# A change to a kernel

A Trainium2 kernel in raw Bass. Each change is traced through the code before it is run; then its result is given, and at the end why.

## The inputs

From the reference program:

~~~python
D_MODEL = 1024
BATCH = 1
SEQ = 1024
DEPTH = 1
N_MIXERS = 2
RMS_EPS = 1e-6
DN_HEAD_DIM = 128
DN_HEADS = D_MODEL // DN_HEAD_DIM
DN_WIDTH = DN_HEADS * DN_HEAD_DIM
DN_CONV = 4
DN_CHUNK = 64
DN_IN = 4 * DN_WIDTH + 2 * DN_HEADS
SWA_HEAD_DIM = 64
SWA_HEADS = D_MODEL // SWA_HEAD_DIM
SWA_KV_HEADS = SWA_HEADS // 8
SWA_GROUP = SWA_HEADS // SWA_KV_HEADS
SWA_QKV = (SWA_HEADS + 2 * SWA_KV_HEADS) * SWA_HEAD_DIM
WINDOW = 128
SWA_BLOCK = WINDOW
NUM_BUCKETS = 32
MAX_DISTANCE = 128
D_FF = 4 * D_MODEL
N_DN_LAYERS = (DEPTH + N_MIXERS - 1) // N_MIXERS
N_SWA_LAYERS = DEPTH // N_MIXERS
CTX_LEN = 256
GRID_W = 64
ATT_HEADS = 8
ATT_KV_HEADS = 2
ATT_GROUP = ATT_HEADS // ATT_KV_HEADS
ATT_HEAD_DIM = 64
ATT_WIDTH = ATT_HEADS * ATT_HEAD_DIM
ATT_KV_WIDTH = ATT_KV_HEADS * ATT_HEAD_DIM
AXIS_DIM = ATT_HEAD_DIM // 2
ROPE_THETA = 10000.0
Q_BLOCK = 128
HG_HEADS = 4
HG_HEAD_DIM = 128
HG_WIDTH = HG_HEADS * HG_HEAD_DIM
MIX_WIDTH = ATT_WIDTH + HG_WIDTH
CHUNK = 64
def setup_inputs(seed=0):
    out = dict(first_inputs(seed))
    for name, value in second_inputs(seed + 1).items():
        if name != "x":
            out[name + "_2"] = value
    return out
def setup_inputs(seed=0):
    import zlib
    import numpy as np
    out = dict(_drawn_inputs(seed))
    spreads = {}
    factors = {'norm_mix': 2.803,
     'norm_mlp': 3.233,
     'norm_final': 2.931,
     'dn_norm_w': 4.665,
     'ctx_2': 8.0,
     'c_ctx_2': 4.302,
     'b_mod_2': 2.704,
     'g_norm1_2': 8.0,
     'g_q_2': 8.0,
     'g_k_2': 8.0,
     'lb_raw_2': 8.0,
     'g_hg_2': 8.0,
     'g_norm2_2': 8.0,
     'g_final_2': 2.732}
    for name, (base, spread) in spreads.items():
        noise = np.random.default_rng([zlib.crc32(name.encode()), seed]).standard_normal(out[name].shape)
        drawn = base * np.exp(spread * noise) if base else spread * noise
        out[name] = __import__('jax').numpy.asarray(drawn.astype(out[name].dtype))
    for name, factor in factors.items():
        out[name] = (out[name] * factor).astype(out[name].dtype)
    return out
~~~

## The kernel

This version passes the check below. Parts that the changes do not touch are left out, as marked.

~~~python
from contextlib import ExitStack
import numpy as np
import concourse.bass as bass
import concourse.mybir as mybir
F32 = mybir.dt.float32
F32R = mybir.dt.float32r
U32 = mybir.dt.uint32
ALU = mybir.AluOpType
ACT = mybir.ActivationFunctionType
AX = mybir.AxisListType
D = 1024
T = 1024
# ... lines 13 to 22 left out
def _par(name, n, at=[0]):
# ... lines 24 to 30 left out
CON = {"ident": 0, "bd64": 128, "triu": 256, "sel": 384, "later": 512, "rot": 640}
# ... lines 32 to 46 left out
    def at(self, *event):
        return self.sem, self.step if self.known is None else self.known[event]
# ... lines 49 to 53 left out
def rows(e, ps, cols, ident):
    n = cols.shape[1]
    for b in range(n):
        last = e.transpose(ps[:, 128 * b:128 * b + 128], cols[:, b:b + 1].broadcast_to([128, 128]), ident)
    return last
def col_sums(e, ps, sq, ones, first, stop, n=8):
    for b in range(n):
        last = e.matmul(ps[:, 128 * b:128 * b + 128], sq[:, 128 * b:128 * b + 128], ones,
# ... lines 62 to 165 left out
        for _ in range(n):
# ... lines 167 to 169 left out
        for _ in range(n):
# ... lines 171 to 212 left out
        for _ in range(n):
# ... lines 214 to 229 left out
        while free is not None and free not in side.done:
# ... lines 231 to 339 left out
class Kernel:
# ... lines 341 to 352 left out
        at, n = PAR[name]
        return self.params[:, at:at + n]
    def con(self, name, n=128):
        return self.con_t[:, CON[name]:CON[name] + n]
    def put(self, at, shape, dt=F32):
# ... lines 358 to 389 left out
    def memory(self):
# ... lines 391 to 394 left out
        self.con_t = top([128, NCON])
# ... lines 396 to 403 left out
        self.ps = self.ctx.enter_context(self.nc.psum_tensor("ps", [128, 4096], F32))[:, :]
        self.psl = [self.ps[:, 1024 * i:1024 * i + 1024] for i in range(4)]
# ... lines 406 to 500 left out
        self.aq, self.at, self.gs, self.mm2 = four("qkv"), four("attend"), four("gla"), four("mlp2")
# ... lines 502 to 519 left out
    def act_roots(self, e, A):
        e.wait_ge(*A.last())
        e.activation(self.st[:, 24:25], self.con("eps", 1), ACT.Sqrt).then_inc(*A.up())
# ... lines 523 to 539 left out
    def gemm_piece(self, e, ps, j, k, part, hi, lo, w0=0, first=True, last=True):
        a, b = blk(self.whi[j % SPL][:, w0:w0 + 1024], k), blk(self.wlo[j % SPL][:, w0:w0 + 1024], k)
        for i, (w, h) in ((0, (a, hi)), (1, (a, lo)), (2, (b, hi))):
            if (i == 2) == (part == 1):
                for half in range(2):
                    c = slice(512 * half, 512 * half + 512)
                    ins = e.matmul(ps[:, c], w, h[:, k, c], start=first and k == 0 and i == 0,
                                   stop=last and k == KT - 1 and i == 2)
        return ins
    def sp_start(self, e):
# ... lines 550 to 556 left out
        e.dma_start(self.con_t, self.a["con"]).then_inc(*self.const.up())
# ... lines 558 to 561 left out
    def pe_start(self, e):
        P, A, V, G = self.n1
        S = self.psl[3]
        for k in range(KT + 1):
            if k == KT - 1:
                e.wait_ge(*self.const.at())
                e.wait_ge(*G.at("acc", KT - 2))
                col_sums(e, self.psl[2], self.d_acc, self.con("ones"), True, False)
                e.wait_ge(*A.at("sq", KT - 1))
                col_sums(e, self.psl[2], self.d_sq[1], self.con("ones"), False, True).then_inc(*P.up("cs"))
# ... lines 572 to 586 left out
            if k == KT:
                e.wait_ge(*V.at("rc"))
                rows(e, self.psl[2], self.st[:, 0:8], self.con("ident")).then_inc(*P.up("rw"))
# ... lines 590 to 599 left out
    def pe_first(self, e):
        P, A, V, G = self.dn
        S = self.psl[3]
        ident = self.con("ident")
        flat = lambda ap: ap.rearrange("p a b -> p (a b)")
        e.wait_ge(*A.at("bt"))
        for b in range(8):
            ins = e.transpose(S[:, 768 + 32 * b:800 + 32 * b], blk(self.d["x0"][0:32], b), ident[0:32, 0:32])
        ins.then_inc(*P.up("gtr"))
        for k in range(KT + 1):
# ... lines 610 to 621 left out
            if k == 3:
                e.wait_ge(*V.at("g4"))
                e.matmul(S[:, 512:576], self.con("triu"), flat(self.g1), start=True, stop=True).then_inc(*P.up("gc"))
            if k == 4:
                e.wait_ge(*V.at("gcum"))
                e.matmul(S[:, 0:64], self.con("sel"), flat(self.gcum), start=True, stop=True).then_inc(*P.up("gs"))
                e.transpose(S[0:64, 640:768], flat(self.gcum), ident).then_inc(*P.up("gr"))
    def act_start(self, e):
        P, A, V, G = self.n1
# ... lines 631 to 654 left out
        P, A, V, G = self.dn
        S = self.psl[3]
# ... lines 657 to 702 left out
        P, A, V, G = self.n1
# ... lines 704 to 722 left out
    def dve_first(self, e):
        P, A, V, G = self.dn
        S, gt = self.psl[3], self.d_gt
# ... lines 726 to 786 left out
        e.tensor_tensor(d3, d3, self.each(self.con("later")), ALU.add).then_inc(*V.up("dd"))
# ... lines 788 to 791 left out
        P, A, V, G = self.n1
# ... lines 793 to 804 left out
        P, A, V, G = self.dn
# ... lines 806 to 842 left out
        P, A, V, G = self.dn
# ... lines 844 to 865 left out
    def pe_delta_half(self, e, h, f, side):
        P, A, V, G = self.dn
        hs = slice(512 * f, 512 * f + 512)
# ... lines 869 to 871 left out
        d, ident = self.d, self.con("ident")
# ... lines 873 to 878 left out
        for n in ns:
            ins = e.transpose(blk(D1, n), blk(k, n), ident)
# ... lines 881 to 894 left out
        for n in ns:
            ins = e.transpose(blk(D1, n), blk(v, n), ident)
# ... lines 897 to 899 left out
        for n in ns:
            ins = e.transpose(blk(D0, n), blk(q, n), ident)
# ... lines 902 to 906 left out
        banks = [D0[:, hs], D1[:, hs]]
        def turned(lv):
            for i, p in enumerate(two):
                ins = e.transpose(blk(banks[lv % 2], i), blk(d["xs"], p), ident)
# ... lines 911 to 913 left out
        for n in ns:
            ins = e.transpose(blk(D1, n), blk(x1, n), ident)
# ... lines 916 to 920 left out
        for lv in range(1, 7):
# ... lines 922 to 939 left out
            else:
                e.wait_ge(*V.at("x0", h, lv, f))
                for n in ns:
                    ins = e.transpose(blk(D0, n), blk(x0, n), ident)
# ... lines 944 to 951 left out
    def pe_delta_rest(self, e, h, side):
        P, A, V, G = self.dn
# ... lines 954 to 957 left out
        def turn(f):
            e.wait_ge(*V.at("on", h, f))
            for n in range(4 * f, 4 * f + 4):
                ins = e.transpose(blk(D1, n), blk(d["kt"], n), self.con("ident"))
# ... lines 962 to 993 left out
        P, A, V, G = self.dn
# ... lines 995 to 1008 left out
        P, A, V, G = self.dn
        e.wait_ge(*G.at("dd", h))
        e.activation(self.d["dt"], self.d["dt"], ACT.Exp).then_inc(*A.up("dt", h))
    def act_delta_half(self, e, h, f, side):
        P, A, V, G = self.dn
        hs = slice(512 * f, 512 * f + 512)
# ... lines 1015 to 1020 left out
        e.activation(d["y"][:, hs], D1[:, hs], ACT.Square).then_inc(*A.up("sqk", h, f))
        if h:
            e.wait_ge(*P.at("ot", h - 1, f))
        e.activation(d["kt"][:, hs], D1[:, hs], ACT.Copy).then_inc(*A.up("kt", h, f))
# ... lines 1025 to 1032 left out
        e.activation(d["vb"][:, hs], D1[:, hs], ACT.Copy).then_inc(*A.up("vt", h, f))
# ... lines 1034 to 1036 left out
        e.activation(d["y"][:, hs], D0[:, hs], ACT.Square).then_inc(*A.up("sqq", h, f))
        yield
        e.wait_ge(*P.at("x1t", h, f))
        e.activation(d["xs"][:, 256 * f:256 * f + 256].rearrange("p (b w) -> p b w", w=2), pairs(D1[:, hs], 1, 1),
                     ACT.Copy).then_inc(*A.up("xs", h, f))
        e.activation(d["x0"][:, hs], D1[:, hs], ACT.Copy).then_inc(*A.up("x0", h, f))
# ... lines 1043 to 1045 left out
        banks = [D0[:, hs], D1[:, hs]]
# ... lines 1047 to 1050 left out
        for lv in range(1, 7):
# ... lines 1052 to 1059 left out
            else:
                e.wait_ge(*P.at("xt", h, lv, f))
                e.activation(d["x1"][:, hs], D0[:, hs], ACT.Copy).then_inc(*A.up("xt", h, lv, f))
            yield 0
        e.wait_ge(*P.at("w", h, f))
        e.activation(self.d_set[h % 2][1][:, hs], D1[:, hs], ACT.Copy, scale=-1.0).then_inc(*A.up("wt", h, f))
        yield
    def act_delta_rest(self, e, h, side):
        P, A, V, G = self.dn
        d, sm = self.d, self.d_sm
        def square(f):
            hs = slice(512 * f, 512 * f + 512)
            e.wait_ge(*P.at("o", h, 4 * f + 3))
            e.activation(d["y"][:, hs], self.psl[3][:, hs], ACT.Square).then_inc(*A.up("sqo", h, f))
# ... lines 1074 to 1099 left out
        P, A, V, G = self.dn
# ... lines 1101 to 1113 left out
    def dve_delta_half(self, e, h, f, side):
        P, A, V, G = self.dn
        hs = slice(512 * f, 512 * f + 512)
# ... lines 1117 to 1120 left out
        m3 = lambda ap: ap[:, hs].rearrange("p (n m) -> p n m", n=4)
        e.wait_ge(*P.at("a", h, f))
        e.wait_ge(*A.at("dt", h))
        e.tensor_tensor(d["at"][:, hs], D0[:, hs], d["dt"][:, hs], ALU.mult).then_inc(*V.up("at", h, f))
# ... lines 1125 to 1143 left out
        odd = lambda ap: chunks(ap[:, hs])[:, :, 1:128:2]
# ... lines 1145 to 1156 left out
        x0, xs = d["x0"][:, hs], d["xs"][:, 256 * f:256 * f + 256]
# ... lines 1158 to 1176 left out
    def dve_delta_rest(self, e, h, side):
        P, A, V, G = self.dn
# ... lines 1179 to 1183 left out
        def mean(f):
            hs, c4 = half(f)
            e.wait_ge(*A.at("sqo", h, f))
            e.tensor_reduce(sm["oo"][:, c4], m3(d["y"][:, hs]), AX.X, ALU.add).then_inc(*V.up())
# ... lines 1188 to 1190 left out
        def scaled(f):
            hs, c4 = half(f)
# ... lines 1193 to 1196 left out
            e.tensor_tensor(m3(d["kt"][:, hs]), m3(D1[:, hs]), sm["or"][:, c4][:, :, None].broadcast_to([128, 4, 128]),
                            ALU.mult).then_inc(*V.up("on", h, f))
        def gated(f):
            hs, c4 = half(f)
            e.wait_ge(*P.at("ot", h, f))
            e.wait_ge(*A.at("ev", 4 * h + 3))
            e.scalar_tensor_tensor(out=self.d_set[h % 2][2][:, hs], in0=D1[:, hs], scalar=self.par("dnw"),
                                   in1=self.d_z[h % 2][:, hs], op0=ALU.mult, op1=ALU.mult).then_inc(*V.up("of", h, f))
# ... lines 1205 to 1232 left out
    def pool_delta(self, e):
        P, A, V, G = self.dn
# ... lines 1235 to 1242 left out
        def one(h, f):
            e.tensor_copy(m3(d["x1"], f), self.each(self.con("ident"), 4)).then_inc(*G.up("one", h, f))
# ... lines 1245 to 1247 left out
        def decay(h):
# ... lines 1249 to 1252 left out
            e.tensor_tensor(d3, d3, self.each(self.con("later")), ALU.add).then_inc(*G.up("dd", h))
# ... lines 1254 to 1258 left out
        for h in range(H1):
# ... lines 1260 to 1265 left out
            for lv in range(2, 7):
# ... lines 1267 to 1278 left out
                if lv in (4, 5):
                    f = lv - 4
                    hs = slice(512 * f, 512 * f + 512)
# ... lines 1282 to 1284 left out
                    e.tensor_tensor(q[:, hs], q[:, hs], d["eg"][:, hs], ALU.mult).then_inc(*G.up("qd", h, f))
# ... lines 1286 to 1344 left out
    def pe_project(self, e, m, sig, name, free):
        P, A, V, G = sig
        j0 = UNIT[name, 0]
        if name == "w_out":
            rows(e, self.psl[3], self.st[:, 32:40], self.con("ident")).then_inc(*P.up("rf"))
# ... lines 1350 to 1367 left out
    def pe_stat(self, e, m, sig, tag):
        P, A, V, G = sig
        e.wait_ge(*G.at("acc", tag, KT - 2))
        col_sums(e, self.psl[3], m["acc"], self.con("ones"), True, False)
        sq = m["sq"][(KT - 1) % 2]
        if m is self.m1:
            e.wait_ge(*A.at("sq", tag, KT - 1))
            col_sums(e, self.psl[3], sq, self.con("ones"), False, True).then_inc(*P.up("cs", tag, KT - 1))
            return
        for f, c in enumerate(HALVES):
            e.wait_ge(*A.at("sq", tag, KT - 1, f))
            ins = col_sums(e, self.psl[3][:, c], sq[:, c], self.con("ones"), False, True, 4)
        ins.then_inc(*P.up("cs", tag, KT - 1))
    def pool_stat(self, e, m, sig, tag):
        P, A, V, G = sig
# ... lines 1383 to 1387 left out
    def pe_stat2(self, e, m, sig, c, ps):
        P, A, V, G = sig
        e.wait_ge(*G.at("acc", "d", KT - 2, c))
        col_sums(e, ps, m["accs"][c], self.con("ones"), True, False)
        e.wait_ge(*A.at("sq", "d", KT - 1, c))
        return col_sums(e, ps, m["sq"][c], self.con("ones"), False, True)
    def pool_stat2(self, e, m, sig):
        P, A, V, G = sig
# ... lines 1396 to 1402 left out
        P, A, V, G = sig
# ... lines 1404 to 1408 left out
        P, A, V, G = sig
# ... lines 1410 to 1413 left out
        P, A, V, G = sig
# ... lines 1415 to 1420 left out
        P, A, V, G = sig
# ... lines 1422 to 1442 left out
    def dve_project(self, e, m, sig, name):
        P, A, V, G = sig
        j0 = UNIT[name, 0]
        for i in range(KT):
# ... lines 1447 to 1449 left out
            x, ps = m["x"][:, i, :], self.psl[i % 3]
# ... lines 1451 to 1454 left out
            e.tensor_tensor(x, x, ps, ALU.add).then_inc(*V.up("add", i))
# ... lines 1456 to 1487 left out
    def pe_mlp(self, e, m, sig, n_ff, ring, up, down, beside=None):
        P, A, V, G = sig
# ... lines 1490 to 1492 left out
        def tokens():
            e.wait_ge(*V.at("rc"))
            for f, c in enumerate(HALVES):
                rows(e, self.psl[2][:, c], self.st[:, 4 * f:4 * f + 4], self.con("ident")).then_inc(*P.up("rw", f))
# ... lines 1497 to 1537 left out
        for kind, f, n in mlp_plan(n_ff, ring):
            if kind == "up":
                if f >= (1 if gated else 2):
                    for _ in range(2 if gated else 1):
                        e.wait_ge(*self.ww.at(j))
                        ps = slot()
                        for k in range(KT):
                            for part in range(2):
                                ins = self.gemm_piece(e, ps, j, k, part, self.b_hi, self.b_lo)
# ... lines 1547 to 1552 left out
            for i in range(8):
                if i % 2 == 0:
                    e.wait_ge(*self.ww.at(j))
                ps = slot()
                for k in range(n):
# ... lines 1558 to 1561 left out
                    for p, (w, u) in enumerate(((wa, m["uhi"]), (wa, m["ulo"]), (wb, m["uhi"]))):
                        for half in range(2):
                            c = slice(512 * half, 512 * half + 512)
                            ins = e.matmul(ps[:, c], w, u[:, at[k], c], start=k == 0 and p == 0,
# ... lines 1566 to 1579 left out
        P, A, V, G = sig
# ... lines 1581 to 1662 left out
        P, A, V, G = sig
# ... lines 1664 to 1683 left out
    def dve_mlp(self, e, m, sig, n_ff, ring, up, down, wcol, shift=None, gate=None, beside=None):
        P, A, V, G = sig
# ... lines 1686 to 1698 left out
        before = {}
        for kind, f, n in mlp_plan(n_ff, ring):
# ... lines 1701 to 1727 left out
            else:
                for i in range(8):
# ... lines 1730 to 1738 left out
                    x, ps = m["x"][:, i, :], self.psl[self.slot_of_down(n_ff, ring, gated, f, i)]
                    if gate is None:
                        e.tensor_tensor(x, x, ps, ALU.add).then_inc(*V.up("down", f, i))
                    else:
                        halves = f + n == n_ff and i == KT - 1
                        for half, c in enumerate(HALVES if halves else [slice(0, T)]):
                            e.scalar_tensor_tensor(out=x[:, c], in0=ps[:, c], scalar=gate[i], in1=x[:, c], op0=ALU.mult,
# ... lines 1746 to 1761 left out
    def pe_modulation(self, e):
        P, A, V, G = self.mm1
        S = self.psl[3]
        for q in range(12):
# ... lines 1766 to 1771 left out
            for c in range(2 if q < 4 else 1):
                for i in range(4):
                    ins = e.matmul(blk(S, 4 * c + i), blk(self.macc[c], i), self.con("ones"), start=True, stop=True)
                ins.then_inc(*P.up("mod", q, c))
        for _ in range(7):
# ... lines 1777 to 1779 left out
        col_sums(e, S, self.c_acc, self.con("ones"), True, True, 2).then_inc(*P.up("cs", "c"))
        for _ in range(4):
            yield
        e.wait_ge(*V.at("rc", "c"))
        rows(e, S[:, 512:768], self.st[:, 32:34], self.con("ident")).then_inc(*P.up("rw", "c"))
    def act_modulation(self, e):
        P, A, V, G = self.mm1
# ... lines 1787 to 1800 left out
        for _ in range(5):
# ... lines 1802 to 1806 left out
        for _ in range(2):
# ... lines 1808 to 1814 left out
        P, A, V, G = self.mm1
        S = self.psl[3]
# ... lines 1817 to 1867 left out
        for _ in range(8):
# ... lines 1869 to 1872 left out
        for _ in range(2):
# ... lines 1874 to 1895 left out
    def pe_between(self, e):
        P, A, V, G = self.b2
        ident = self.con("ident")
        j4, j0 = UNIT["win", 4], UNIT["win", 0]
        e.wait_ge(*V.at("rc"))
        rows(e, self.psl[2], self.st[:, 0:8], ident).then_inc(*P.up("rw"))
# ... lines 1902 to 1919 left out
        P, A, V, G = self.b2
# ... lines 1921 to 1938 left out
        P, A, V, G = self.b2
# ... lines 1940 to 1943 left out
        e.reciprocal(st[:, 0:8], st[:, 8:16]).then_inc(*V.up("rc"))
        e.wait_ge(*P.at("rw"))
        def scaled(k):
            if k >= 3:
                e.wait_ge(*V.at("l", k - 3))
            e.scalar_tensor_tensor(out=self.n_z[k % 3], in0=self.x1[:, k, :], scalar=self.wfa[:, k:k + 1], in1=self.psl[2],
                                   op0=ALU.mult, op1=ALU.mult).then_inc(*V.up("z", k))
        scaled(0)
        for k in range(KT):
            if k + 1 < KT:
                scaled(k + 1)
            e.wait_ge(*A.at("h", k))
            e.scalar_tensor_tensor(out=self.b_lo[:, k, :], in0=self.n_z[k % 3], scalar=self.mod[:, k, 0:1],
                                   in1=self.b_hi[:, k, :].bitcast(F32), op0=ALU.add,
                                   op1=ALU.subtract).then_inc(*V.up("l", k))
        e.wait_ge(*P.at("cs", "f"))
        e.tensor_scalar(st[:, 32:40], self.psl[3][:, 0:1024:128], 1.0 / D, EPS, ALU.mult, ALU.add).then_inc(*V.up("msf"))
        self.dve_weights(e, UNIT["win", 4] + 3)
    CHAIN_Z = (0, 1, 2, 1, 2)
    CHAIN_SLOT = (0, 1, 1, 0, 1)
    CHAIN_BEHIND = (None, None, 1, 0, 2)
    def qkv_order(self, on, chain):
        side = GlaSide(on, attention_projections)
        chains = [chain(n, side) for n in range(5)]
        left = list(range(5))
        turn = 0
        while left:
            alone = left == [4] and 4 in side.ready
            for n in left[0:2]:
                if next(chains[n], self) is self:
                    left.remove(n)
                    side.done.add(n)
                elif alone and turn in (0, 1, 3):
                    on.maximum((0, 1, 3).index(turn))
                side.fill(1 if alone else 2)
            turn += alone
        side.finish()
    def qkv_parts(self, n):
        z = self.z[n]
        return [("c", z[:, 0:TC], TC), ("x", z[:, TC:TA], T)] if n == 0 else [("x", z[:, 0:T], T)]
    def sp_qkv(self, e):
        e.wait_ge(*self.aq[1].at("ev", ("win", 4), 2))
        e.dma_start(self.cos, self.a["rope"][0]).then_inc(*self.ropel.up())
        e.dma_start(self.sin, self.a["rope"][1]).then_inc(*self.ropel.up("rope"))
        self.qkv_order(SpSide(self, e), lambda n, side: self.sp_qkv_chain(e, n, side))
        self.after_qkv(e)
    def after_qkv(self, e):
        e.wait_ge(*self.xst.end())
        for s in self.aq:
            e.wait_ge(*s.end())
        for s in self.stack:
            e.wait_ge(*s.end())
    def sp_qkv_chain(self, e, n, side):
        P, A, V, G = self.aq
        half = [slice(0, 64), slice(64, 128)]
        while n not in side.ready or self.CHAIN_BEHIND[n] not in side.done | {None}:
            yield
        for tag, z, w in self.qkv_parts(n):
            for _ in range(4):
                yield
            if n == 0:
                if tag == "x":
                    yield
                    yield
                c = slice(0, TC) if tag == "c" else slice(TC, TA)
                e.wait_ge(*A.at("th", n, tag))
                for g in range(2):
                    k = self.ks[g]
                    e.dma_start(k[half[1 - g], c].bitcast(F32), k[half[g], c].bitcast(F32)).then_inc(*self.stack[0].up(n, tag, g))
            else:
                yield
                yield
                e.wait_ge(*V.at("tl", n, tag))
                for g in range(2):
                    e.dma_start(self.qs[g][half[1 - g], n - 1, :].bitcast(F32), z[half[g], :]).then_inc(*self.stack[n % 3].up(n, tag, g))
    def pe_qkv(self, e):
        side = PeSide(self, e, self.aq)
        side.free = [("ev", ("win", 4), 0), ("ev", ("win", 4), 0), ("ev", ("win", 0), 0)]
        self.qkv_order(side, lambda n, side: self.pe_qkv_chain(e, n, side))
    def pe_qkv_chain(self, e, n, side):
# ... lines 2024 to 2040 stand in the diff
            ins.then_inc(*P.up("ht", n, tag))
            yield
            if tag == "x":
                e.wait_ge(*V.at("hz", n, tag))
                for half in range(2):
                    c = slice(512 * half, 512 * half + 512)
                    ins = e.matmul(S[:, c], self.con("rot"), z[:, c], start=True, stop=True)
                ins.then_inc(*P.up("ro", n))
                yield
                yield
    def act_qkv(self, e):
        self.qkv_order(ActSide(self, e, self.aq, self.qkv_into), lambda n, side: self.act_qkv_chain(e, n, side))
        self.after_qkv(e)
    def qkv_into(self, e, u, c):
        P, A, V, G = self.aq
        i = u[1]
        if i == 5:
            e.wait_ge(*V.at("tl", 0, "x"))
            return self.z[0][:, c], ACT.Copy
        n = i + 1
        if n > 2:
            e.wait_ge(*V.at("tl", n - 2, "x"))
            e.wait_ge(*self.stack[n - 2].at(n - 2, "x", 1))
        return self.z[n][:, c.start - TC:c.stop - TC], ACT.Copy
    def act_qkv_chain(self, e, n, side):
        P, A, V, G = self.aq
        half = [slice(0, 64), slice(64, 128)]
        sq, st = self.a_sq[self.CHAIN_SLOT[n]], self.a_st[self.CHAIN_SLOT[n]]
        while n not in side.ready or self.CHAIN_BEHIND[n] not in side.done | {None}:
            yield
        for tag, z, w in self.qkv_parts(n):
            k = w // 128
            if n >= 2:
                e.wait_ge(*V.at("tl", self.CHAIN_BEHIND[n], "x"))
            elif n == 0 and tag == "x":
                e.wait_ge(*V.at("tl", 0, "c"))
            e.wait_ge(*A.last())
            e.activation(sq[:, 0:w], z, ACT.Square).then_inc(*A.up("hs", n, tag))
            yield
            yield
            e.wait_ge(*V.at("hm", n, tag))
            e.activation(st[:, 16:16 + 2 * k], st[:, 0:2 * k], ACT.Sqrt).then_inc(*A.up("hr", n, tag))
            yield
            yield
            if tag == "x":
                yield
                yield
            e.wait_ge(*V.at("rp" if tag == "x" else "hz", n, tag))
            c = slice(0, TC) if tag == "c" else slice(TC, TA)
            if n == 1:
                e.wait_ge(*self.xst.end())
            for g in range(2):
                to = self.ks[g][half[g], c] if n == 0 else self.qs[g][half[g], n - 1, :]
                ins = e.activation(to, z[half[g], :], ACT.Copy)
            ins.then_inc(*A.up("th", n, tag))
    def dve_qkv(self, e):
        e.wait_ge(*self.b2[1].at("rtf"))
        e.reciprocal(self.st[:, 32:40], self.st[:, 40:48]).then_inc(*self.aq[2].up("rf"))
        self.qkv_order(DveSide(self, e), lambda n, side: self.dve_qkv_chain(e, n, side))
    def dve_qkv_chain(self, e, n, side):
        P, A, V, G = self.aq
        half = [slice(0, 64), slice(64, 128)]
        i = self.CHAIN_SLOT[n]
        S, sq, st = self.psl[2 + i], self.a_sq[i], self.a_st[i]
        gain = self.par("gq" if n else "gk")
        while n not in side.ready or self.CHAIN_BEHIND[n] not in side.done | {None}:
            yield
        for tag, z, w in self.qkv_parts(n):
            k = w // 128
            yield
            e.wait_ge(*P.at("hp", n, tag))
            e.tensor_scalar(st[:, 0:2 * k], S[:, 0:2 * k], 1.0 / 64, EPS, ALU.mult, ALU.add).then_inc(*V.up("hm", n, tag))
            yield
            e.wait_ge(*A.at("hr", n, tag))
            e.reciprocal(st[:, 0:2 * k], st[:, 16:16 + 2 * k]).then_inc(*V.up())
            e.wait_ge(*V.last())
            e.tensor_copy(sq[:, 0:w].rearrange("p (a b) -> p a b", b=64),
                          st[:, 0:2 * k][:, :, None].broadcast_to([128, 2 * k, 64])).then_inc(*V.up("hw", n, tag))
            yield
            e.wait_ge(*P.at("ht", n, tag))
            e.scalar_tensor_tensor(out=z, in0=z, scalar=gain, in1=S[:, 0:w], op0=ALU.mult,
                                   op1=ALU.mult).then_inc(*V.up("hz", n, tag))
            yield
            if tag == "x":
                yield
                e.wait_ge(*P.at("ro", n))
                e.wait_ge(*self.ropel.at("rope"))
                e.tensor_tensor(sq, S, self.sin, ALU.mult)
                e.tensor_tensor(z, z, self.cos, ALU.mult).then_inc(*V.up())
                e.wait_ge(*V.last())
                e.tensor_tensor(z, z, sq, ALU.add).then_inc(*V.up("rp", n, tag))
                yield
            c = slice(0, TC) if tag == "c" else slice(TC, TA)
            e.wait_ge(*A.at("th", n, tag))
            for g in range(2):
                if n == 0:
                    ins = e.tensor_tensor(self.kx[g][half[g], c], z[half[g], :], self.ks[g][half[g], c].bitcast(F32), ALU.subtract)
                else:
                    ins = e.tensor_tensor(z.bitcast(F32R)[half[g], :], z[half[g], :],
                                          self.qs[g][half[g], n - 1, :].bitcast(F32), ALU.subtract)
            ins.then_inc(*V.up("tl", n, tag))
    def pool_qkv(self, e):
        P, A, V, G = self.aq
        e.wait_ge(*self.b2[2].at("msf"))
        for g in range(2):
            b = 64 - 64 * g
            e.memset(self.kx[g].bitcast(F32)[b:b + 64, :], 0.0).then_inc(*G.up())
            e.wait_ge(*G.last())
            e.memset(self.kx[g].bitcast(F32)[b:b + 4, :], 1.0)
        e.wait_ge(*A.at("tv", ("win", 5), 2))
        e.wait_ge(*self.stack[0].at(3, "x", 1))
        e.memset(self.vx.bitcast(F32)[:, :, 64:128], 1.0).then_inc(*G.up("fill"))
        self.after_qkv(e)
    def attend_banks(self):
        ps = self.ps
        return ([ps[:, 1536:1536 + TA], ps[:, 0:TA]], ps[:, TA:TA + 128], [ps[:, 1536 + 512 * i:2048 + 512 * i] for i in range(3)],
                [ps[:, 3072:3584], ps[:, 3584:4096]])
    def attend_rows(self, i):
        n, g = divmod(i, 2)
        return slice(128 * n, 128 * n + 128), g, slice(64 * g, 64 * g + 64), 64 - 64 * g
    def sp_attend(self, e):
        P, A, V, G = self.at
        for i in range(16):
            qc, g, r, base = self.attend_rows(i)
            e.wait_ge(*V.at("of", i))
            ao = self.ao[r, :].rearrange("r (a p q) -> r a p q", a=2, p=2)
            for p in range(2):
                e.dma_start(self.scratch[0][64 * p:64 * p + 64, 2 * g:2 * g + 2, qc],
                            ao[:, :, p, :]).then_inc(*self.attst[i % 4].up(i, p))
        self.sp_weights(e, UNIT["win", 14] + 4)
    def after_attend(self, e):
        for s in self.at:
# ... lines 2173 to 2178 stand in the diff
        qc, g, r, base = self.attend_rows(0)
        if j == 0:
            e.wait_ge(*self.aq[1].at("th", 0, "x"))
            e.wait_ge(*self.stack[0].at(0, "x", 1))
            e.wait_ge(*self.aq[2].at("rp", 3, "x"))
        else:
            e.wait_ge(*V.at("mx", 0, j - 1))
        e.wait_ge(*self.aq[1].at("th", n, "x"))
        e.wait_ge(*self.stack[n % 3].at(n, "x", 1))
        for c in (slice(0, 512), slice(512, 1024), slice(1024, TA)):
            ins = e.matmul(mx[:, c], self.qs[g][:, j, qc], self.ks[g][:, c], start=True, stop=True)
        ins.then_inc(*P.up("mm", 0, j))
    def dve_maximum(self, e, j):
        P, A, V, G = self.at
        e.wait_ge(*P.at("mm", 0, j))
        e.tensor_reduce(self.amax[:, j:j + 1], self.attend_banks()[0][0], AX.X, ALU.max).then_inc(*V.up("mx", 0, j))
    def pe_attend(self, e):
        P, A, V, G = self.at
        MX, MT, S, O = self.attend_banks()
        def maxima(i, j):
            qc, g, r, base = self.attend_rows(i)
            e.wait_ge(*(V.at("mx", i, j - 1) if j else V.at("q2", i - 1)))
            for c in (slice(0, 512), slice(512, 1024), slice(1024, TA)):
                ins = e.matmul(MX[1][:, c], self.qs[g][:, j, qc], self.ks[g][:, c], start=True, stop=True)
            ins.then_inc(*P.up("mm", i, j))
        def turn(i):
            base = self.attend_rows(i)[3]
            e.wait_ge(*V.at("ng", i))
            e.transpose(MT[0:base + 4, :], self.aneg[:, 0:base + 4], self.con("ident")).then_inc(*P.up("mt", i))
        e.wait_ge(*self.aq[1].at("tv", ("win", 5), 2))
        self.pe_maximum(e, 3)
        turn(0)
        for t in range(162):
            if t < 160:
                i, b = divmod(t, 10)
                qc, g, r, base = self.attend_rows(i)
                if i < 15 and b in (0, 2, 5, 7):
                    maxima(i + 1, (0, 2, 5, 7).index(b))
                if i < 15 and b == 9:
                    turn(i + 1)
                if b == 0:
                    e.wait_ge(*V.at("q2", i))
                    e.wait_ge(*G.at("qx", i))
                if t == 0:
                    for tag in "cx":
                        e.wait_ge(*self.aq[2].at("tl", 0, tag))
                    e.wait_ge(*self.aq[3].at("fill"))
                if t >= 3:
                    e.wait_ge(*A.at("ex", t - 3))
                e.matmul(S[t % 3], blk(self.ks[g], b), self.qs[g][:, :, qc], start=True, stop=False)
                e.matmul(S[t % 3], blk(self.kx[g], b), self.qx[g], start=False, stop=True).then_inc(*P.up("s", t))
            if t >= 2:
                i, b = divmod(t - 2, 10)
                g = i % 2
                e.wait_ge(*A.at("ex", t - 2))
                if b == 0 and i >= 2:
                    e.wait_ge(*V.at("of", i - 2))
                if t == 2:
                    e.wait_ge(*V.at("vlo"))
                    e.wait_ge(*G.at("vz"))
                v, w = (x[:, b, 64 * g:64 * g + 128] for x in (self.vx, self.vlo))
                e.matmul(O[i % 2], v, self.phi[(t - 2) % 3], start=b == 0, stop=False)
                e.matmul(O[i % 2], w, self.phi[(t - 2) % 3], start=False, stop=False)
                e.wait_ge(*(V if b in self.LOW else G).at("lo", t - 2))
                e.matmul(O[i % 2], v, self.plo[(t - 2) % 3], start=False, stop=b == 9).then_inc(*P.up("pv", t - 2))
    def act_attend(self, e):
        P, A, V, G = self.at
        MX, MT, S, O = self.attend_banks()
        e.wait_ge(*self.stack[0].at(3, "x", 1))
        for j, raw in enumerate(self.vraw):
            n = min(4, 10 - 4 * j)
            to = self.vx[:, 4 * j:4 * j + n, :].rearrange("p b (a m) -> p b a m", a=3)[:, :, 0:3:2, :]
            e.wait_ge(*self.aq[1].at("tv", ("win", 5), j))
            e.activation(to, raw.rearrange("p (b a m) -> p b a m", b=n, a=2), ACT.Copy).then_inc(*A.up("vx", j))
        for t in range(160):
            e.wait_ge(*P.at("s", t))
            if t >= 3:
                e.wait_ge(*(V if (t - 3) % 10 in self.LOW else G).at("lo", t - 3))
            e.activation(self.prob[t % 3], S[t % 3], ACT.Exp, scale=0.125).then_inc(*A.up("e", t))
            if t >= 3:
# ... lines 2259 to 2266 left out
    def dve_attend(self, e):
        P, A, V, G = self.at
        MX, MT, S, O = self.attend_banks()
# ... lines 2270 to 2284 left out
        def shift(i):
# ... lines 2286 to 2295 left out
            e.tensor_tensor(self.qx[g][own], MT[own, None, :].broadcast_to([4, 4, 128]),
                            self.con("head", 4)[own, :, None].broadcast_to([4, 4, 128]), ALU.mult).then_inc(*V.up("q2", i))
# ... lines 2298 to 2326 left out
        P, A, V, G = self.at
# ... lines 2328 to 2370 left out
    def pe_gla(self, e):
        P, A, V, G = self.gs
        side = self.gla_side(PeSide(self, e, self.gs))
        D0, D1 = self.psl[2], self.psl[3]
        B, ident = self.B, self.con("ident")
        for h in range(4):
# ... lines 2377 to 2401 left out
            for n in "fb":
# ... lines 2403 to 2407 left out
                for i, c in enumerate(self.GLA_ORDER[n]):
                    if i == 8 and n == "f":
                        e.wait_ge(*V.at("put", h, 6))
                    ins = e.transpose(blk(D0, i) if i < 8 else blk(D1, 0), blk(k[n], c), ident)
# ... lines 2412 to 2432 left out
            col_sums(e, D1, B["sq"], self.con("ones"), True, True).then_inc(*P.up("ocs", h))
            side.fill(self.gla_fill(h, 6))
            e.wait_ge(*V.at("orc", h))
            rows(e, D0, self.small[:, 16:24], ident).then_inc(*P.up("orow", h))
# ... lines 2437 to 2440 left out
        P, A, V, G = self.gs
# ... lines 2442 to 2465 left out
        P, A, V, G = self.gs
# ... lines 2467 to 2504 left out
        P, A, V, G = self.gs
# ... lines 2506 to 2535 left out
    def dve_gla(self, e):
        P, A, V, G = self.gs
# ... lines 2538 to 2542 left out
        def put(mask, ps, *event):
            e.wait_ge(*V.last())
            e.copy_predicated(cols3(B["at"]), self.each(mask).bitcast(U32), cols3(ps)).then_inc(*V.up(*event))
        for h in range(4):
# ... lines 2547 to 2569 left out
            put(self.con("ident"), D0, "put", h, "d")
# ... lines 2571 to 2620 left out
    def pool_gla(self, e):
        P, A, V, G = self.gs
        B = self.B
# ... lines 2624 to 2650 left out
    def wide_bank(self, v, role):
        n = 3 * (v % 2) + role
        return self.ps[:, 512 * n:512 * n + 512]
    def wide_quad(self, v, name):
        n = 4 * v + 2 * (name[0] == "2") + (name[1] == "2")
        return self.ps[:, 512 * n:512 * n + 512]
# ... lines 2657 to 2660 left out
        P, A, V, G = self.mm2
# ... lines 2662 to 2722 left out
    def pe_wide(self, e, w):
        P, A, V, G = self.mm2
# ... lines 2725 to 2727 left out
        for f, c in enumerate(HALVES):
            rows(e, self.psl[3][:, c], self.st[:, 4 * f:4 * f + 4], self.con("ident")).then_inc(*P.up("rw", f))
        for v in range(2):
            for k in range(KT):
                part = 2 * (k // 4)
                for f in range(2):
# ... lines 2734 to 2736 left out
                    for c in range(2):
# ... lines 2738 to 2741 left out
                        ps = self.wide_quad(v, "12"[c] + "12"[f])
                        for n, (m, h) in enumerate(((a, x), (a, y), (b, x))):
                            ins = e.matmul(ps, m, h, start=k == 0 and n == 0, stop=k == KT - 1 and n == 2)
                        if f and k % 4 == 3:
                            ins.then_inc(*P.up("st", v, part + c))
        for s in range(8, len(w.steps)):
            v, i = w.steps[s]
            if v < w.na:
# ... lines 2750 to 2768 left out
                ps = self.wide_bank(v, (0, 1, 0, 1, 0, 2, 0)[i])
                for k in range(4):
# ... lines 2771 to 2774 left out
                    for n, (m, h) in enumerate(((a, x), (a, y), (b, x))):
                        ins = e.matmul(ps, m, h, start=i in (0, 1, 5) and k == 0 and n == 0, stop=k == 3 and n == 2,
# ... lines 2777 to 2797 left out
            for j in range(2):
                ps = self.wide_half(t, (0, 1, 0, 1, 0, 2, 0)[i], j)
                for p in range(pairs):
                    a, c = blk(hi, j * pairs + p), blk(lo, j * pairs + p)
                    x, y = b[:, p, 0:512], b[:, p, 512:1024]
                    for m, (l, h) in enumerate(((a, x), (a, y), (c, x))):
                        ins = e.matmul(ps, l, h, start=i in (0, 1, 5) and p == 0 and m == 0 and r == 0,
# ... lines 2805 to 2807 left out
        col_sums(e, self.psl[3], w.dacc, self.con("ones"), True, False)
        for n in (6, 7):
            e.wait_ge(*A.at("dh", n))
            ins = col_sums(e, self.psl[3][:, 0:512], w.dhb[n % 4], self.con("ones"), False, n == 7, 4)
        ins.then_inc(*P.up("cs", "d"))
    def act_wide_high(self, e, w, s):
        P, A, V, G = self.mm2
# ... lines 2815 to 2828 left out
        P, A, V, G = self.mm2
# ... lines 2830 to 2835 left out
        P, A, V, G = self.mm2
# ... lines 2837 to 2936 left out
    def dve_wide(self, e, w):
        P, A, V, G = self.mm2
# ... lines 2939 to 2941 left out
        for i in range(KT):
# ... lines 2943 to 2945 left out
            x, ps = self.x2[:, i, :], self.psl[i % 3]
# ... lines 2947 to 2954 left out
            for f, c in enumerate(HALVES if i == KT - 1 else [slice(0, T)]):
                e.scalar_tensor_tensor(out=x[:, c], in0=ps[:, c], scalar=mod[:, 16 + i, 0:1], in1=x[:, c], op0=ALU.mult,
# ... lines 2957 to 3043 left out
        P, A, V, G = self.mm2
# ... lines 3045 to 3056 left out
    def dve_wide_join(self, e, w, v, i):
        P, A, V, G = self.mm2
# ... lines 3059 to 3062 left out
        bank = self.wide_bank(v, (1, 0, 2, 0)[i - 3])
        e.wait_ge(*P.at("st", v, i))
        if i < 6:
# ... lines 3066 to 3071 left out
            if v % 2 == 0:
                e.tensor_tensor(out, kept, bank, ALU.add).then_inc(*V.up("q" + name, v))
                return
            e.tensor_tensor(out, kept, bank, ALU.add).then_inc(*V.up("add" + name, v))
# ... lines 3076 to 3080 left out
        e.tensor_tensor(out, bank, w.sa[name], ALU.mult).then_inc(*V.up("q" + name, v))
    def pool_wide(self, e, w):
        P, A, V, G = self.mm2
# ... lines 3084 to 3151 left out
    def pe_last(self, e):
        P, A, V, G = self.mm2
        e.wait_ge(*V.at("rc2"))
        for f, c in enumerate(HALVES):
            rows(e, self.psl[2][:, c], self.st[:, 4 * f:4 * f + 4], self.con("ident")).then_inc(*P.up("rw2", f))
    def act_last(self, e):
        P, A, V, G = self.mm2
# ... lines 3159 to 3162 left out
        P, A, V, G = self.mm2
# ... lines 3164 to 3284 left out
        P, A, V, G = k.dn
# ... lines 3286 to 3296 left out
        P, A, V, G = k.dn
# ... lines 3298 to 3325 left out
        P, A, V, G = k.dn
# ... lines 3327 to 3347 left out
class PeSide:
    def __init__(self, k, e, sig):
        self.k, self.e, self.sig = k, e, sig
        self.free = [None, None, None]
        self.bank = [k.ps[:, 0:512], k.ps[:, 512:1024], k.ps[:, 1024:1024 + TC]]
# ... lines 3353 to 3363 left out
    def piece(self, u, k, part):
# ... lines 3365 to 3367 left out
        for p, i, last in piece_steps(k, part, ctx):
# ... lines 3369 to 3371 left out
            ins = e.matmul(self.bank[p], (hi, hi, lo)[i], x, start=k == 0 and i == 0, stop=last)
# ... lines 3373 to 3375 left out
    def turn(self, u, j):
# ... lines 3377 to 3379 left out
        for b in range(4 * j, min(4 * j + 4, 10)):
            ins = e.transpose(s.ps[:, 512 * j + 128 * (b - 4 * j):512 * j + 128 * (b - 4 * j) + 128],
                              blk(tmp, b), s.con("ident"))
# ... lines 3383 to 3387 left out
class ActSide:
# ... lines 3389 to 3398 left out
    def piece(self, u, k, part):
        s, e = self.k, self.e
        ctx = with_context(u)
        for p, i, last in piece_steps(k, part, ctx):
            if last:
# ... lines 3404 to 3406 left out
                e.activation(out, s.ps[:, 512 * p:512 * p + w], func).then_inc(*self.sig[1].up("ev", u, p))
    def turn(self, u, j):
        pass
    def turned(self, u):
# ... lines 3411 to 3413 left out
        for j in range(3):
            n = min(4, 10 - 4 * j)
            if u == ("win", 5):
                if j == 0:
                    e.wait_ge(*s.ww.at(UNIT["win", 14] + 1))
                e.activation(s.vraw[j], s.ps[:, 512 * j:512 * j + 128 * n], ACT.Copy).then_inc(*self.sig[1].up("tv", u, j))
                continue
            e.activation(out[:, 4 * j:4 * j + n, :], s.ps[:, 512 * j:512 * j + 128 * n].rearrange("p (b m) -> p b m", b=n),
# ... lines 3422 to 3470 left out
def constants():
# ... lines 3472 to 3474 left out
    put("ident", np.eye(128))
    put("bd64", (i[:, None] // 64 == i[None, :] // 64))
# ... lines 3477 to 3493 left out
def host_inputs(i):
# ... lines 3495 to 3498 left out
        at, n = PAR[name]
# ... lines 3500 to 3520 left out
    return {
        "x": feature_major(f["x"][0]),
        "con": constants(),
# ... lines 3524 to 3549 left out
    for _ in range(2):
# ... lines 3551 to 3567 left out
~~~

## The check

Each version is built for the chip and then run in the instruction-level simulator with its race detector on. The run must end, and the outputs must be finite and agree with the reference within bounds. A version can fail by a data race, a semaphore race, a deadlock, NaN or inf, wrong values, a read of memory that it has not written, or a refusal by the build. The simulator fills memory that was never written with NaN and refuses most reads of bytes that still belong to an earlier tile.

## Change 1, to the kernel above

~~~diff
--- before.py
+++ after.py
@@ -2024,17 +2024,23 @@
         P, A, V, G = self.aq
         i = self.CHAIN_SLOT[n]
         S, sq, st = self.psl[2 + i], self.a_sq[i], self.a_st[i]
-        ind = self.con("bd64").rearrange("p (a b) -> p a b", b=64)[:, :, 0]
+        ind, spare = self.con("bd64").rearrange("p (a b) -> p a b", b=64)[:, :, 0], self.ps[:, 1536:2048]
         while n not in side.ready or self.CHAIN_BEHIND[n] not in side.done | {None}:
             yield
         for tag, z, w in self.qkv_parts(n):
             yield
+            if 0 < n < 4:
+                e.wait_ge(*A.at("hs", 0, "c"))
+                self.pe_idle(e, spare, 2)
             e.wait_ge(*A.at("hs", n, tag))
             for b in range(w // 128):
                 ins = e.matmul(S[:, 2 * b:2 * b + 2], blk(sq, b), ind, start=True, stop=True)
             ins.then_inc(*P.up("hp", n, tag))
             yield
             yield
+            if 0 < n < 4:
+                e.wait_ge(*A.at("hs", 0, "c"))
+                self.pe_idle(e, spare, 2)
             e.wait_ge(*V.at("hw", n, tag))
             for b in range(w // 128):
                 ins = e.transpose(blk(S, b), blk(sq, b), self.con("ident"))
@@ -2173,6 +2179,9 @@
             e.wait_ge(*s.end())
         for s in self.attst:
             e.wait_ge(*s.end())
+    def pe_idle(self, e, bank, n):
+        for _ in range(n):
+            e.matmul(bank[:, 0:256], self.con("ident"), self.con_t[:, 0:256], start=True, stop=True)
     def pe_maximum(self, e, j):
         P, A, V, G = self.at
         mx, n = self.attend_banks()[0][0], j + 1
~~~

### Trace

1. Hunk 1, `pe_qkv_chain`: adds the name `spare = self.ps[:, 1536:2048]`, and at two places per tag, under `if 0 < n < 4`, a wait on `A.at("hs", 0, "c")` followed by `self.pe_idle(e, spare, 2)`. Hunk 2 adds `Kernel.pe_idle`, n matmuls into `bank[:, 0:256]` with `self.con("ident")` stationary and `self.con_t[:, 0:256]` moving, with no increment. No semaphore step count changes.

2. Operands. The PSUM tensor is `[128, 4096]` F32, so a 2 KiB bank is 512 columns and 1536:2048 is exactly bank 3. The write covers 1536:1792, 256 columns in one bank. `ident` is at 0 and `bd64` at 128, so `con_t[:, 0:256]` is 128 partitions by 256, from SBUF, F32 on both sides. Contraction is 128 and output is 128 by 256: legal. The bytes were loaded by the `con` DMA, waited for in `pe_start` by `e.wait_ge(*self.const.at())`, and `ident` and `bd64` are still read by this same chain.

3. Trips. Chains 1, 2 and 3 have one part, `("x", z[:, 0:T], T)`, so each has two idle places of two matmuls: 12 in all. Chains 0 and 4 have none.

4. Who else uses bank 3 while the chains run? Chain slots give `psl[2]` (2048:3072) or `psl[3]` (3072:4096). `PeSide.bank` is 0:512, 512:1024 and 1024:1280; its `turn` writes `512 * j` for j 0..2, ending at 1280. `ActSide` reads `s.ps[:, 512 * p:512 * p + w]` and the same turn ranges. None reaches 1536.

5. Does `pe_maximum` meet it? `attend_banks()[0][0]` is 1536:1536+TA, and the three column slices put TA at 1280 for five context and token spans, so it starts in bank 3, and DVE reads it in `dve_maximum`. `on.maximum` is called only when `alone`, that is `left == [4]`. Chains 1 to 3 have then been removed, their last idle already issued on PE. Each maximum is a later TensorE write with `start=True`; the Trainium skill's PSUM page says PSUM writes of matmuls land in issue order. No idle follows a maximum, so the DVE read never coincides with an idle.

6. What read bank 3 before the chains? `side.free` is `("ev", ("win", 4), 0)` twice and `("ev", ("win", 0), 0)` for the third bank. This suggests that `pe_between` put win 0 in `psl[1]`, banks 2 and 3, with ACT evicting it. Could an idle overwrite or collide with that read? For n = 1 the first idle comes after `e.wait_ge(*A.at("hs", 0, "c"))`. In `act_qkv` chain 0 emits that Square at its first turn past the readiness loop. Both `free` events carry the A signal of `aq`, and units 4 and 0 are not among those `qkv_into` places (it handles 5, and otherwise i + 1 with V waits from n > 2), which fits their eviction before `act_qkv`. ACT is strict FIFO and the increments rise in order, so hs(0,"c") covers the eviction. The lines of `act_between` that would show it are left out.

7. Earlier still, DVE reads `psl[1]` for the mlp down sums. `pe_between` starts with `e.wait_ge(*V.at("rc"))`, the statistic of all of x1, which comes after those additions. That covers any DVE reader of bank 3.

8. Can the added wait stall PE? Chain 0 goes first in `left[0:2]` and at its second turn waits for hs(0,"c") itself; chain 1's idle is at its own second turn, right after. ACT's Square for hs(0,"c") needs z[0], already evicted, and `A.last()`. It needs nothing from an idle. For n = 2 and 3 the value is long past. The event name exists, since `A.up("hs", n, tag)` is called with (0, "c").

9. Neighbours and flags. The hp matmuls go to `S` in banks 4 to 7; the idle clears bits only in bank 3. The side's open accumulation groups in banks 0 to 2 are untouched. The following `ins.then_inc` stays on the real matmul or transpose, as `ins` is rebound in the loop and `pe_idle` returns nothing used.

10. Afterwards, `S` in `pe_attend` takes 1536 + 512i with `start=True` for each group, so leftover idle values are overwritten. MX[1] lies at 0:1280. Nothing reads the idle output.

11. Weighing: no certain fault was found. The riskiest new access is the first idle of chain 1 into bank 3, against ACT's eviction of win 0; `e.wait_ge(*A.at("hs", 0, "c"))` closes it, with a remainder of doubt over the unprinted eviction order. The forecast is a pass, with a race as the likeliest alternative.

Verdict before the run: it passes the check (chance of passing: 88 in 100).

### Result

The version passed the check.

## Why change 1 passed

A near version failed with a data race:

~~~text
PsumBankConflict: PSUM bank conflict (core 0): PE WRITE(ps) and the earlier Activation READ(ps) both use PSUM bank 3, partitions 0-31, and nothing orders them: the earlier instruction is Activation instruction #834 and engine PE is only synchronized with Activation instructions through #833.
Prior Instruction I-24380 : ACT Activation wait:S[product_done]>=137 out=[dt.float32@b106_set:[[1024, 128], [1, 1024]]] in=[dt.float32@ps_set+1024:[[4096, 128], [1, 1024]], 0, 1, 0] func=ActivationFunctionType.Copy  update:S[qkv_act]++1
[cut]
~~~

From that version to this one:

~~~diff
--- before.py
+++ after.py
@@ -2031,4 +2031,5 @@
             yield
             if 0 < n < 4:
+                e.wait_ge(*A.at("hs", 0, "c"))
                 self.pe_idle(e, spare, 2)
             e.wait_ge(*A.at("hs", n, tag))
@@ -2039,4 +2040,5 @@
             yield
             if 0 < n < 4:
+                e.wait_ge(*A.at("hs", 0, "c"))
                 self.pe_idle(e, spare, 2)
             e.wait_ge(*V.at("hw", n, tag))
~~~

The fragile place is the first idle of chain 1. `spare = self.ps[:, 1536:2048]` is bank 3, and `pe_idle` writes columns 1536 to 1791 there on all 128 partitions.

The near version lacks only the two `e.wait_ge(*A.at("hs", 0, "c"))` lines. Its message names an Activation Copy from `ps_set+1024`, 1024 columns wide. That is banks 2 and 3, which is `psl[1]`. The Copy is #834, and PE was synchronized only through #833. It updates `qkv_act`, so it is likely the eviction `("ev", ("win", 0), 0)` in the list `side.free`. The printed part of the message does not name the PE instruction; it is likely an idle matmul.

With the wait, PE stops until the Square of chain 0 has completed. The PSUM page says the ScalarE queue is strict FIFO, and the clean run implies that #834 stands before that Square. The eviction has then finished reading before the first idle writes.

The deciding rule comes from the message and the PSUM page alike: two engines on one bank and quadrant need an order, whatever the columns. After that wait no printed chain line uses bank 3 until `pe_maximum`, and each group there begins with `start=True` on the same engine. The idle result is read by nothing printed.

On a chip. No chip run of this version is shown, and a pass in the simulator leaves that open.

The trace in hindsight. The forecast was right, and step 6 decided it: it picked the win 0 eviction in `psl[1]` and the line that orders it. It rested on left-out lines, and the near message now supports the bank, the engine and the signal. Its aside that unit 0 is "not among those `qkv_into` places" does not follow: for i = 0 that code returns `self.z[1]`.

Step 8 says chain 0 "waits for hs(0,"c") itself; chain 1's idle is at its own second turn, right after". The near run contradicts this: such an earlier wait would already have covered #834. Readiness is set in left-out lines. The pass settles that the added wait does not deadlock.

Step 5's value of 1280 for TA is right, but its reason is not: the column slices do not fix TA, which is one context part of 256 plus 1024 tokens.

Step 7 rested on left-out lines.

To carry over. When dummy matmuls are put into a PSUM bank that looks spare, find the last access of each other engine to that bank in the preceding phase, and check that PE is ordered behind it before the first dummy write, for example by a wait on that access or on a later compute instruction of that strict FIFO engine.
